# A change to a kernel

A Trainium2 kernel in Tile. Each change is traced through the code before it is run; then its result is given, and at the end why.

## The reference

~~~python
import math
import jax, jax.numpy as jnp
from jax import lax
import numpy as np
D_MODEL = 1024
BATCH = 1
SEQ = 2048
DEPTH = 1
MEM_LEN = 256
ATT_WIDTH = D_MODEL // 2
HEAD_DIM = 64
N_ATT_HEADS = ATT_WIDTH // HEAD_DIM
CONV_WIDTH = D_MODEL - ATT_WIDTH
CONV_K = 3
DILATED_PATTERNS = ((128, 1), (512, 4), (2048, 16))
N_MEM_HEADS = 4
MEM_HEAD_DIM = D_MODEL // N_MEM_HEADS
D_FF = 4 * D_MODEL
NORM_EPS = 1e-6
NEG_INF = -1e30
IN_COLS = 3 * ATT_WIDTH + 3 * CONV_WIDTH
kernel_name = "hybrid_dilated_attn_shortconv_block"
def rms_norm(x, g):
    xf = x.astype(jnp.float32)
    y = xf * lax.rsqrt(jnp.mean(xf * xf, axis=-1, keepdims=True) + NORM_EPS)
    return (y * g.astype(jnp.float32)).astype(x.dtype)
def dilated_window_attention(q, k, v, window, dilation):
    b, s, h, e = q.shape
    steps = window // dilation
    span = steps * dilation
    s_pad = -(-s // span) * span
    nb = s_pad // span
    pad = ((0, 0), (0, s_pad - s), (0, 0), (0, 0))
    def blocks(t):
        return jnp.pad(t, pad).reshape(b, nb, steps, dilation, h, e)
    def with_prev(t):
        prev = jnp.pad(t, ((0, 0), (1, 0), (0, 0), (0, 0), (0, 0), (0, 0)))[:, :-1]
        return jnp.concatenate([prev, t], axis=2)
    qb = blocks(q)
    kk = with_prev(blocks(k))
    vv = with_prev(blocks(v))
    scale = 1.0 / math.sqrt(e)
    scores = jnp.einsum('bnqrhe,bnkrhe->bnrhqk', qb, kk).astype(jnp.float32) * scale
    i = jnp.arange(steps)[:, None]
    j = jnp.arange(2 * steps)[None, :]
    band = (j >= i) & (j <= i + steps)
    has_prev = (jnp.arange(nb) > 0)[:, None, None]
    valid = band[None] & (has_prev | (j[None] >= steps))
    scores = jnp.where(valid[None, :, None, None], scores, NEG_INF)
    lse = jax.nn.logsumexp(scores, axis=-1)
    p = jnp.exp(scores - lse[..., None]).astype(v.dtype)
    o = jnp.einsum('bnrhqk,bnkrhe->bnqrhe', p, vv)
    o = o.reshape(b, s_pad, h, e)[:, :s]
    lse = jnp.transpose(lse, (0, 1, 4, 2, 3)).reshape(b, s_pad, h)[:, :s]
    return o, lse
def short_gated_conv(bg, cg, xc, conv_w):
    u = cg * xc
    up = jnp.pad(u, ((0, 0), (CONV_K - 1, 0), (0, 0)))
    s = u.shape[1]
    conv = sum(up[:, tap:tap + s] * conv_w[tap] for tap in range(CONV_K))
    return bg * conv
def hybrid_mixer(h, w_in, conv_w, g_attn_out, g_conv_out, w_out):
    b, s, _ = h.shape
    proj = h @ w_in
    q, k, v, bg, cg, xc = jnp.split(proj, 6, axis=-1)
    q = q.reshape(b, s, N_ATT_HEADS, HEAD_DIM)
    k = k.reshape(b, s, N_ATT_HEADS, HEAD_DIM)
    v = v.reshape(b, s, N_ATT_HEADS, HEAD_DIM)
    outs, lses = [], []
    for window, dilation in DILATED_PATTERNS:
        o, lse = dilated_window_attention(q, k, v, window, dilation)
        outs.append(o)
        lses.append(lse)
    mix_w = jax.nn.softmax(jnp.stack(lses, axis=0), axis=0)
    attn = jnp.einsum('pbsh,pbshe->bshe', mix_w, jnp.stack(outs, axis=0).astype(jnp.float32))
    attn = attn.astype(h.dtype).reshape(b, s, ATT_WIDTH)
    conv = short_gated_conv(bg, cg, xc, conv_w)
    merged = jnp.concatenate([rms_norm(attn, g_attn_out), rms_norm(conv, g_conv_out)], axis=-1)
    return merged @ w_out
def memory_cross_attention(h, mem_n, w_q_mem, w_kv_mem, w_o_mem):
    b, s, _ = h.shape
    q = (h @ w_q_mem).reshape(b, s, N_MEM_HEADS, MEM_HEAD_DIM)
    kv = mem_n @ w_kv_mem
    k, v = jnp.split(kv, 2, axis=-1)
    k = k.reshape(b, MEM_LEN, N_MEM_HEADS, MEM_HEAD_DIM)
    v = v.reshape(b, MEM_LEN, N_MEM_HEADS, MEM_HEAD_DIM)
    scores = jnp.einsum('bshe,bmhe->bhsm', q, k).astype(jnp.float32) / math.sqrt(MEM_HEAD_DIM)
    p = jax.nn.softmax(scores, axis=-1).astype(v.dtype)
    o = jnp.einsum('bhsm,bmhe->bshe', p, v).reshape(b, s, D_MODEL)
    return o @ w_o_mem
def squared_relu_mlp(h, w_up, w_down):
    a = jax.nn.relu(h @ w_up)
    return (a * a) @ w_down
def setup_inputs(seed: int = 0) -> dict:
    key = jax.random.key(seed)
    ks = jax.random.split(key, 17)
    f32 = jnp.float32
    def dense(k, fan_in, shape, gain=1.0):
        return jax.random.normal(k, shape, f32) * (gain * fan_in ** -0.5)
    def gain(k, n):
        return 1.0 + 0.02 * jax.random.normal(k, (n,), f32)
    return {
        "x": jax.random.normal(ks[0], (BATCH, SEQ, D_MODEL), f32),
        "mem": jax.random.normal(ks[1], (BATCH, MEM_LEN, D_MODEL), f32),
        "g_mix": gain(ks[2], D_MODEL),
        "w_in": dense(ks[3], D_MODEL, (D_MODEL, IN_COLS)),
        "conv_w": dense(ks[4], CONV_K, (CONV_K, CONV_WIDTH)),
        "g_attn_out": gain(ks[5], ATT_WIDTH),
        "g_conv_out": gain(ks[6], CONV_WIDTH),
        "w_out": dense(ks[7], D_MODEL, (D_MODEL, D_MODEL), 0.5),
        "g_xattn": gain(ks[8], D_MODEL),
        "g_mem": gain(ks[9], D_MODEL),
        "w_q_mem": dense(ks[10], D_MODEL, (D_MODEL, D_MODEL)),
        "w_kv_mem": dense(ks[11], D_MODEL, (D_MODEL, 2 * D_MODEL)),
        "w_o_mem": dense(ks[12], D_MODEL, (D_MODEL, D_MODEL), 0.5),
        "g_mlp": gain(ks[13], D_MODEL),
        "w_up": dense(ks[14], D_MODEL, (D_MODEL, D_FF)),
        "w_down": dense(ks[15], D_FF, (D_FF, D_MODEL), 0.5),
        "g_final": gain(ks[16], D_MODEL),
    }
def reference(x, mem, g_mix, w_in, conv_w, g_attn_out, g_conv_out, w_out,
              g_xattn, g_mem, w_q_mem, w_kv_mem, w_o_mem,
              g_mlp, w_up, w_down, g_final):
    for _ in range(DEPTH):
        x = x + hybrid_mixer(rms_norm(x, g_mix), w_in, conv_w, g_attn_out, g_conv_out, w_out)
        x = x + memory_cross_attention(rms_norm(x, g_xattn), rms_norm(mem, g_mem),
                                       w_q_mem, w_kv_mem, w_o_mem)
        x = x + squared_relu_mlp(rms_norm(x, g_mlp), w_up, w_down)
    return rms_norm(x, g_final)
_drawn_inputs = setup_inputs
def setup_inputs(seed=0):
    import zlib
    import numpy as np
    out = dict(_drawn_inputs(seed))
    spreads = {}
    factors = {'g_mix': 3.424,
     'g_attn_out': 8.0,
     'g_conv_out': 8.0,
     'g_xattn': 8.0,
     'g_mem': 8.0,
     'g_mlp': 4.941,
     'g_final': 2.866}
    for name, (base, spread) in spreads.items():
        noise = np.random.default_rng([zlib.crc32(name.encode()), seed]).standard_normal(out[name].shape)
        drawn = base * np.exp(spread * noise) if base else spread * noise
        out[name] = __import__('jax').numpy.asarray(drawn.astype(out[name].dtype))
    for name, factor in factors.items():
        out[name] = (out[name] * factor).astype(out[name].dtype)
    return out
~~~

## The kernel

This version passes the check below. Parts that the changes do not touch are left out, as marked.

~~~python
import concourse.bass as bass
from concourse import mybir
F32 = mybir.dt.float32
F32R = mybir.dt.float32r
AF = mybir.ActivationFunctionType
OP = mybir.AluOpType
AX = mybir.AxisListType
PSUM = bass.MemoryType.PSUM
T, D, FF, J = 2048, 1024, 4096, 256
KC = D // 128
NTB = T // 512
HT = 1024
EPS = 1e-6
NEG = -1e30
NPAGE, NW, NS = 20, 6, 10
def f(ap):
    return ap.bitcast(F32)
class Later:
    def __init__(self):
        self.t, self.n, self.todo = 0, 0, []
    def at(self, d, fn, *args):
        self.todo.append((self.t + d, self.n, fn, args))
        self.n += 1
    def tick(self):
        self.t += 1
        due = sorted(x for x in self.todo if x[0] <= self.t)
        self.todo = [x for x in self.todo if x[0] > self.t]
        for _, _, fn, args in due:
            fn(*args)
    def flush(self):
        while self.todo:
            self.tick()
def body(tc, a, out):
    with tc.manual_schedule():
        _body(tc, a, out)
def _body(tc, a, out):
    nc = tc.nc
    pe, dve, act, pool, sp = nc.tensor, nc.vector, nc.scalar, nc.gpsimd, nc.sync
    cp = tc.alloc_tile_pool(name="const", bufs=1)
    dp = tc.alloc_tile_pool(name="dram", bufs=1, space=bass.MemoryType.DRAM)
    mp = tc.alloc_tile_pool(name="main", bufs=1)
    pp = tc.alloc_tile_pool(name="psum", bufs=1, space=PSUM)
    lt = Later()
    later, tick = lt.at, lt.tick
    def page(shape, dt=F32):
        return mp.tile(shape, dt, name="pg", tag="pg", bufs=NPAGE)
    def w4(shape, dt=F32):
        return mp.tile(shape, dt, name="w4", tag="w4", bufs=NW)
    def s2(shape, dt=F32):
        return mp.tile(shape, dt, name="s2", tag="s2", bufs=NS)
    def bank(shape=(128, 512)):
        return pp.tile(list(shape), F32, name="ps", tag="ps", bufs=8)
    def const(name, shape):
        t = cp.tile(shape, F32, name=name)
        sp.dma_start(t, a[name])
        return t
    vd = dp.tile([3, T, 512], F32, name="vd")
    qkd = dp.tile([4, 4, 128, T], F32, name="qkd")
    bgd = dp.tile([NTB, 128, 4, 512], F32, name="bgd")
    ud = dp.tile([2, 128, 4, 512], F32, name="ud")
    cvd = dp.tile([4, 128, T], F32, name="cvd")
    atd = dp.tile([4, 128, T], F32, name="atd")
    x1d = dp.tile([KC, 128, T], F32, name="x1d")
    aqd = dp.tile([2, 2, 128, 4, 512], F32, name="aqd")
    wbd = dp.tile([2, 2, 128, 4, 512], F32, name="wbd")
    ptd = dp.tile([2, 2, 2, 128, 4, 512], F32, name="ptd")
    x2d = dp.tile([KC, 128, T], F32, name="x2d")
    memd = dp.tile([128, KC, J], F32, name="memd")
    mzd = dp.tile([4, 2, 3, 2, T], F32, name="mzd")
    btd = dp.tile([4, 3, 2, T], F32, name="btd")
    def split(hi, lo, src, eng=None):
        act.activation(hi, src, AF.Copy)
        (eng or dve).tensor_tensor(lo, src, f(hi), OP.subtract)
    def mm3(ps, items):
        n = len(items)
        for i, (wh, wl, xh, xl) in enumerate(items):
            pe.matmul(ps, wh, xh, start=i == 0, stop=False)
            pe.matmul(ps, wh, xl, start=False, stop=False)
            pe.matmul(ps, wl, xh, start=False, stop=i == n - 1)
    def rsqrt(dst, src, n, width):
        tmp = cp.tile([128, 32], F32, name="tmp", bufs=2)
        ms, s, r, t = (tmp[:, i * n:(i + 1) * n] for i in range(4))
        dve.tensor_scalar(ms, src, 1.0 / width, EPS, OP.mult, OP.add)
        act.activation(s, ms, AF.Sqrt)
        dve.reciprocal(r, s)
        dve.tensor_tensor(t, r, r, OP.mult)
        dve.tensor_tensor(t, t, ms, OP.mult)
        dve.tensor_scalar(t, t, -0.5, 1.5, OP.mult, OP.add)
        dve.tensor_tensor(dst, r, t, OP.mult)
    def rows(acc, to=None):
        n = acc.shape[1] // 128
        if to is None:
            to = cp.tile([128, 4], F32, name="rsum", bufs=3)[:, :n]
        tp = bank()[:, :n * 128]
        for j in range(n):
            pe.transpose(tp[:, j * 128:j * 128 + 128], acc[:, j * 128:j * 128 + 128], ident)
        dve.tensor_reduce(to, tp.rearrange("p (j c) -> p j c", c=128), op=OP.add, axis=AX.X)
        return to
    def rows_pe(acc):
        st = bank()
        n = acc.shape[1] // 128
        for j in range(n):
            pe.matmul(st[:, j:j + 1], acc[:, j * 128:j * 128 + 128], ones, start=True, stop=True)
        return st[:, :n]
    def bcast(r):
        rb = bank()
        n = r.shape[1]
        for j in range(n):
            pe.transpose(rb[:, j * 128:j * 128 + 128], r[:, j:j + 1].to_broadcast([128, 128]), ident)
        return rb[:, :n * 128]
    def rvec():
        return cp.tile([128, 8], F32, name="rvec", bufs=4)
    def addsq(acc, c, eng=None):
        if acc is None:
            acc = s2([128, c.shape[1]])
            act.activation(acc, c, AF.Square)
            return acc
        sq = s2([128, c.shape[1]])
        act.activation(sq, c, AF.Square)
        (eng or pool).tensor_tensor(acc, acc, sq, OP.add)
        return acc
    class Weights:
        def __init__(self, srcs, deep):
            self.srcs, self.deep, self.raw, self.hl = srcs, deep, {}, {}
        def load(self, i):
            if i >= len(self.srcs) or i in self.raw:
                return
            i -= i % 2
            t = page([128, 2, KC, 128])
            for j in range(2):
                self.raw[i + j] = t[:, j]
                sp.dma_start(t[:, j], self.srcs[i + j].rearrange("p (k c) -> p k c", k=KC))
        def split(self, i):
            if i < len(self.srcs) and i not in self.hl:
                self.load(i)
                self.hl[i] = w4([128, KC, 128], F32R), w4([128, KC, 128], F32R)
                for j, e in enumerate((dve if i else pool, pool)):
                    split(*(t_[:, 4 * j:4 * j + 4] for t_ in (*self.hl[i], self.raw[i])), e)
        def get(self, i):
            for d in range(2 + self.deep):
                self.split(i + d)
            for d in range(2, 7):
                self.load(i + d)
            return self.hl[i]
    order = (1, 2, 6, 7, 4, 5, 3)
    QUAD = [(0, 0), (0, 1), (1, 0), (1, 1)]
    DST = {1: (0, 0), 2: (0, 0), 6: (0, 1), 7: (1, 1), 4: (1, 0), 5: (1, 1), 3: (0, 1)}
    DONE = (2, 4, 5, 3)
    KIND = dict(enumerate(["vg", "ux", "qk"] * 2 + [None] * 2 + ["w", "w", "s", "s", "o", "o"] + ["up", "down"] * 8, -2))
    NS_ = len(KIND) - 2
    KEEP = {g: kd in ("ux", "qk", "up") or g == 1 for g, kd in KIND.items()}
    BQ = {g: {} for g in KIND}
    WQ, WP, OP_, S2_, TS, C = {}, {}, {}, {}, {}, {}
    LOOK = 4
    WHOLE = {(g, p) for g in range(-2, 12) if KIND[g] and (g == -2) for p in ((4, 5) if g == -2 else (2, 4))}
    bk, pss, OUT = {}, {}, {}
    WSUM = ({3: (-2, -1, 4, 5), 2: (-2, -1, 4, 5), 1: (14, 15, 16, 17), 4: (18, 19, 20, 21)},
            {3: (-2, -1, 2, 4), 2: (-2, 0, 3, 5), 1: (10, 13, 14, 17), 4: (18, 19, 20, 21)})
    OSUM = ({3: (0, 1, 2, 3), 2: (0, 1, 2, 3), 4: (6, 7, 8, 9), 1: (10, 11, 12, 13)},
            {3: (7, 7, 8, 8), 4: (11, 11, 12, 12), 1: (15, 15, 16, 16)})
    def w_load(g, i, j):
        WQ[g, i, j] = t_ = page([128, 4, 512])
        kd = KIND[g]
        if kd == "s":
            for m in range(4):
                t0 = g % 2 * HT + i * 512 + m * 128
                sp.dma_start(t_[:, m].rearrange("p (k c) -> p k c", k=4),
                             x1d[4 * j:4 * j + 4, :, t0:t0 + 128].rearrange("k p c -> p k c"))
        elif kd == "o":
            sp.dma_start(t_, wbd[i, j])
        else:
            src, r = {"vg": ("w_in", 0), "ux": ("w_in", 8), "qk": ("w_in", 16), "w": ("w_out", 0)}.get(kd, ("w_" + kd, (g - 12) // 2 % 4 * 8))
            if kd == "w":
                j = 1 - j
            sp.dma_start(t_, a[src][r + 4 * i:r + 4 * i + 4, :, j * 512:j * 512 + 512].rearrange("m p c -> p m c"))
    def w_src(g, p, m):
        return S2_[m] if p in (6, 3) else WQ[g, *{1: (0, 0), 2: (0, 1), 7: (0, 0), 4: (1, 1), 5: (1, 0)}[p]][:, m]
    def w_hi(n):
        g, r = divmod(n, 28)
        p, m = order[r // 4], r % 4
        if (g, p) in WHOLE:
            return
        src = w_src(g, p, m)
        if KIND[g] == "vg" and m > 1:
            WP[n] = t_ = page([128, 2, 4, 256], F32R) if m == 2 else WP[n - 1]
            hi, lo = (t_[:, l, :, m % 2 * 128:m % 2 * 128 + 128] for l in range(2))
            src = src.rearrange("p (k c) -> p k c", k=4)
        else:
            WP[n] = t_ = w4([128, 2, 4, 128], F32R)
            hi, lo = (t_[:, l].rearrange("p k c -> p (k c)") for l in range(2))
        act.activation(hi, src, AF.Copy)
        WP["lo", n] = lo, src, hi
    def w_lo(n, eng):
        if (n // 28, order[n % 28 // 4]) in WHOLE:
            return
        lo, src, hi = WP.pop(("lo", n))
        eng.tensor_tensor(lo, src, f(hi), OP.subtract)
    def w_sum(g, i, m):
        a11, a12, a21, a22 = (WQ[g, i_, j][:, m] for i_, j in QUAD)
        eng = pool if g == 6 and m > 1 else dve
        if i == 3:
            eng.tensor_tensor(a11, a11, a21, OP.subtract)
        if i == 2:
            S2_[m] = s2([128, 512])
            eng.tensor_tensor(S2_[m], a22, a11, OP.subtract)
        if i == 1:
            dve.tensor_tensor(a21, a21, a22, OP.add)
        if i == 4:
            dve.tensor_tensor(S2_[m], a12, S2_[m], OP.subtract)
    def o_sum(g, i, k):
        b11, b12, b21, b22 = (BQ[g][q][:, k] for q in QUAD)
        if g == -2:
            x, kx, y, op, to = {3: (b22, 4, b12, OP.subtract, b12), 2: (b11, 0, b12, OP.add, b11),
                                4: (b21, 4, b11, OP.subtract, b21), 1: (b22, 4, b11, OP.subtract, b11)}[i]
            dve.scalar_tensor_tensor(to, x, g_mix[:, kx + k:kx + k + 1], y, op0=OP.mult, op1=op)
            return
        if KEEP[g]:
            x, y, op = {3: (b12, b11, OP.subtract), 4: (b21, b12, OP.subtract), 1: (b22, b12, OP.subtract)}[i]
            to = TS[g, i, k] = s2([128, 512])
        else:
            x, y, op, to = {3: (b22, b12, OP.subtract, b12), 2: (b11, b12, OP.add, b11),
                            4: (b21, b11, OP.subtract, b21), 1: (b22, b11, OP.subtract, b11)}[i]
        dve.tensor_tensor(to, x, y, op)
    def o_src(g, p, k):
        if KEEP[g] and p in (7, 4, 5):
            return TS[g, {7: 3, 4: 4, 5: 1}[p], k]
        q = ({1: (0, 0), 2: (1, 0), 6: (0, 1), 3: (1, 1)} if KEEP[g] else
             {1: (0, 0), 2: (1, 0), 6: (0, 0), 7: (0, 1), 4: (1, 0), 5: (0, 0), 3: (1, 1)})[p]
        return BQ[g][q][:, k]
    def o_hi(o, k):
        g, r = divmod(o, 7)
        p = order[r]
        if (g, p) in WHOLE:
            return
        if k == 0:
            OP_[o] = [page([128, 4, 512], F32R) for l in range(2)]
        src = o_src(g, p, k)
        hi, lo = (OP_[o][l][:, k] for l in range(2))
        gk = {1: k, 2: 4 + k, 3: 4 + k}.get(p) if g == -2 else None
        if gk is None:
            act.activation(hi, src, AF.Copy)
        else:
            act.activation(hi, src, AF.Copy, scale=g_mix[:, gk:gk + 1])
        OP_["lo", o, k] = lo, src, hi, gk
    def o_lo(o, k, eng):
        if (o // 7, order[o % 7]) in WHOLE:
            return
        lo, src, hi, gk = OP_.pop(("lo", o, k))
        if gk is None:
            eng.tensor_tensor(lo, src, f(hi), OP.subtract)
        else:
            eng.scalar_tensor_tensor(lo, src, g_mix[:, gk:gk + 1], f(hi), op0=OP.mult, op1=OP.subtract)
    plan, post = {}, {}
    def put(n, *job):
        plan.setdefault(n, []).append(job)
    def after(n, *job):
        post.setdefault(n, []).append(job)
    def w_eng(n):
        g = n // 28
        if g == -2:
            return dve if n in (V0 + 13, V0 + 15, V0 + 17) else pool
        return dve if n % 4 == 1 and (KIND[g] in ("ux", "up", "down") and g != 19 or g == 10) else pool
    steps = [n for n in range(-56, NS_ * 28) if KIND[n // 28]]
    W0, V0 = 6 * 28, -56
    def w_at(n):
        if W0 <= n < W0 + 4:
            return W0 + (-2, -1, 0, 0)[n - W0], W0 + (-1, 0, 0, 1)[n - W0]
        if V0 + 8 <= n < V0 + 12:
            return (V0 + 7 + (n - V0 - 8) // 2,) * 2
        return n - LOOK, n - LOOK + 1
    def o_at(n, k):
        if n == V0:
            return n - 4, n - 4
        if n == V0 + 8:
            return (V0 + 6 + k // 2,) * 2
        return n - 4 + k // 2, n - 3 + k // 2
    for n in steps:
        put(w_at(n)[0], w_hi, n)
        if n % 4 == 0:
            for k in range(4):
                put(o_at(n, k)[0], o_hi, n // 4, k)
    put(V0 + 4, lambda: x_half())
    for n in steps:
        put(w_at(n)[1], w_lo, n, w_eng(n))
        if n % 4 == 0:
            for k in range(4):
                put(o_at(n, k)[1], o_lo, n // 4, k, dve)
    for g in KIND:
        if KIND[g]:
            for fn, tab in ((w_sum, WSUM[KEEP[g]]), (o_sum, OSUM[KEEP[g]])):
                for i, ds in tab.items():
                    for m, d in enumerate(ds):
                        if g == 6 and i in (2, 3):
                            d = (1, 2, 4, 5)[m] if fn is w_sum else (3, 3, 4, 4)[m]
                        if g == -2 and i in (2, 3):
                            d = (6 if fn is w_sum else 5) + m // 2
                        if g == -2 and fn is o_sum and i == 4:
                            d = 8 + m
                        put(28 * g + d, fn, g, i, m)
        if KIND[g] and g + 1 < NS_ and KIND[g + 1]:
            for d, q in ((13, (0, 0)), (19, (1, 1)), (21, (1, 0)), (22, (0, 1))):
                after(28 * g + d, w_load, g + 1, *q)
    def ahead(n):
        for fn, *args in plan.pop(n, ()):
            fn(*args)
    def behind(n):
        for fn, *args in post.pop(n, ()):
            fn(*args)
    def done(n):
        g, r = divmod(n, 28)
        OUT[KIND[g]](g, order[r // 4], r % 4, pss.pop(n))
    def step(n, prev=True):
        if prev:
            done(n - 1)
        ahead(n)
        pss[n] = mlp_mm(n)
        behind(n)
        tick()
    def mlp_mm(n, cols=slice(0, 512), mid=None):
        r = n % 28
        p, m = order[r // 4], r % 4
        if cols.start == 0:
            if p in (1, 2, 5):
                bk[p, m] = bank()
        ps = bk[{6: 1, 7: 1, 4: 1, 3: 5}.get(p, p), m][:, cols]
        if (n // 28, p) in WHOLE:
            return whole_mm(n, p, m, ps)
        wt, o = WP[n], OP_[n // 4]
        if KIND[n // 28] == "vg" and m > 1:
            for t in range(2):
                ts = slice((2 * m - 4 + t) * 128, (2 * m - 3 + t) * 128)
                for k in range(4):
                    for j, (l, x) in enumerate(((0, 0), (0, 1), (1, 0))):
                        pe.matmul(ps[:, t * 256:t * 256 + 256], o[x][:, k, ts], wt[:, l, k],
                                  start=t == k == j == 0 and p in (1, 2, 5), stop=k == 3 and j == 2, skip_group_check=True)
            return ps
        for k in range(4):
            for j, (l, x) in enumerate(((0, 0), (0, 1), (1, 0))):
                pe.matmul(ps, wt[:, l, k], o[x][:, k, cols], start=k == 0 and j == 0 and p in (1, 2, 5),
                          stop=k == 3 and j == 2, skip_group_check=True)
            if mid and k == 1:
                mid()
        return ps
    def whole_mm(n, p, m, ps):
        g = n // 28
        for t in range(2 if KIND[g] == "vg" and m > 1 else 1):
            for k in range(4):
                x, to = o_src(g, p, k), ps
                w = w_src(g, p, m)[:, k * 128:k * 128 + 128]
                if KIND[g] == "vg" and m > 1:
                    b = 2 * m - 4 + t
                    qi = {2: (0, 1), 4: (1, 1), 5: (1, 0)}[p]
                    w, x = x[:, b * 128:b * 128 + 128], WQ[g, *qi][:, 2:4, k * 128:k * 128 + 128]
                    to = ps[:, t * 256:t * 256 + 256].rearrange("p (j c) -> p j c", j=2)
                pe.matmul(to, w, x, start=t == k == 0 and p in (1, 2, 5), stop=k == 3, skip_group_check=True)
        return ps
    def half(hf, j):
        return slice(hf * HT + j * 512, hf * HT + j * 512 + 512)
    acc_ = {}
    def square(key, y, eng):
        sq = s2([128, 512])
        act.activation(sq, y, AF.Square)
        if key not in acc_:
            acc_[key] = sq
        else:
            later(1, eng.tensor_tensor, acc_[key], acc_[key], sq, OP.add)
    def dma(dst, src):
        sp.dma_start(dst, src)
    XH = [{}, {}]
    BQ.update({-1: XH[0], 0: XH[0], 1: XH[1], 2: XH[1], 3: XH[1]})
    XR, rx, rbx = BQ[-2], {}, {}
    def h_load(to, hf, i, j):
        to[i, j] = page([128, 4, 512])
        sp.dma_start(to[i, j], a["xT"][:, 4 * i:4 * i + 4, half(hf, j)])
    WQ[-2, 0, 0] = page([128, 4, 512])
    XR[0, 0] = page([128, 4, 512])
    g_mix = cp.tile([128, KC], F32, name="g_mix")
    sp.dma_start(WQ[-2, 0, 0][:, 0], a["w_in"][0, :, :512])
    for k in range(4):
        sp.dma_start(XR[0, 0][:, k], a["xT"][:, k, :512])
        if k == 0:
            sp.dma_start(g_mix, a["g_mix"])
    for m in range(1, 4):
        sp.dma_start(WQ[-2, 0, 0][:, m], a["w_in"][m, :, :512])
    ones = cp.tile([128, 1], F32, name="ones")
    dve.memset(ones, 1.0)
    dummy = cp.tile([128, 1], F32, name="dummy")
    act.activation(dummy, ones, AF.Sqrt)
    WQ[-2, 0, 1] = page([128, 4, 512])
    sp.dma_start(WQ[-2, 0, 1][:, 0], a["w_in"][0, :, 512:])
    h_load(XR, 0, 1, 0)
    for m in range(1, 4):
        sp.dma_start(WQ[-2, 0, 1][:, m], a["w_in"][m, :, 512:])
    h_load(XR, 0, 0, 1)
    h_load(XR, 0, 1, 1)
    w_load(-2, 1, 0)
    WQ[-2, 1, 1] = page([128, 4, 512])
    for m in range(4):
        sp.dma_start(WQ[-2, 1, 1][:, m], a["w_in"][4 + m, :, 512:])
    ident = const("ident", [128, 128])
    g_ac = const("g_ac", [128, KC])
    g_x = const("g_xattn", [128, KC])
    g_mem = const("g_mem", [128, KC])
    g_mlp = const("g_mlp", [128, KC])
    g_fin = const("g_final", [128, KC])
    cw = const("conv_w", [128, 4, 3])
    r1 = cp.tile([128, 16], F32, name="r1")
    r1s = cp.tile([128, 16], F32, name="r1s")
    ss2 = cp.tile([128, 16], F32, name="ss2")
    rc = cp.tile([128, 16], F32, name="rc")
    X01 = XR[0, 1]
    def x_half():
        XR[0, 1] = page([128, 4, 512])
        for k in range(4):
            act.activation(XR[0, 1][:, k], X01[:, k], AF.Copy, scale=g_mix[:, k:k + 1])
    def h_sq(hf, i, j, k):
        x = XH[1][i, j] if hf else X01 if (i, j) == (0, 1) else XR[i, j]
        square(("x", hf, j), x[:, k], pool)
    def h_rows(hf, j):
        st = rows(acc_["x", hf, j])
        rx[hf, j] = rvec()
        rsqrt(rx[hf, j][:, :4], st, 4, D)
    def h_rb(hf, j):
        rbx[hf, j] = s2([128, 512])
        act.activation(rbx[hf, j], bcast(rx[hf, j][:, :4]), AF.Copy)
    def h_scale(hf, i, j, k):
        x = XH[hf][i, j][:, k]
        dve.scalar_tensor_tensor(x, x, g_mix[:, 4 * i + k:4 * i + k + 1], rbx[hf, j], op0=OP.mult, op1=OP.mult)
    def h_sum(hf, k):
        b11, b12, b21, b22 = (XH[hf][q][:, k] for q in QUAD)
        dve.tensor_tensor(b12, b22, b12, OP.subtract)
        dve.tensor_tensor(b12, b11, b12, OP.add)
    def store_v(b, i, vs):
        a_, rr = divmod(b, 4)
        cs = slice(i * 256, i * 256 + 256)
        sp.dma_start(vd[2, b * 128:b * 128 + 128, cs], vs)
        sp.dma_start(vd[1].rearrange("(n rr a u) c -> rr a n u c", n=4, rr=4, a=4)[rr, a_][:, :, cs], vs)
        sp.dma_start(vd[0].rearrange("(n r u) c -> r n u c", n=16, r=16)[b][:, :, cs], vs)
    def vg_out(g, p, m, ps):
        i, j = DST[p]
        if (g, i, j) not in C:
            C[g, i, j] = page([128, 4, 512])
        c = C[g, i, j][:, m]
        if p in (1, 6, 7, 4):
            act.activation(c, ps, AF.Copy)
        else:
            dve.tensor_tensor(c, ps, c, OP.add)
        if p in DONE:
            later(9 if g < 0 and p == 2 else 1, vg_done, g, i, j, m)
    def vg_done(g, i, j, m):
        hf = (g + 2) // 3
        c = C[g, i, j]
        if m < 2:
            if hf == 0:
                dve.tensor_tensor(c[:, m], c[:, m], rbx[0, j], OP.mult)
            if m == 1:
                later(1, dma, bgd[2 * hf + j, :, 2 * i:2 * i + 2], c[:, 0:2])
            return
        for t in range(2):
            b = 2 * m - 4 + t
            vs = c[:, m, t * 256:t * 256 + 256]
            if hf == 0:
                act.activation(vs, vs, AF.Copy, scale=rx[0, j][:, b:b + 1])
            later(1, store_v, hf * 8 + j * 4 + b, i, vs)
    for i, j, ds in ((0, 0, (2, 2, 3, 3)), (1, 0, (6, 6, 7, 7)), (1, 1, (8, 8, 9, 9)), (0, 1, (10, 10, 11, 11))):
        for k in range(4):
            after(V0 + ds[k], h_sq, 0, i, j, k)
    for d, fn, j in ((10, h_rows, 0), (11, h_rb, 0), (13, h_rows, 1), (14, h_rb, 1)):
        after(V0 + d, fn, 0, j)
    for hf, n, q in ((0, V0, {(0, 0): 12, (1, 0): 16, (1, 1): 19, (0, 1): 21}),
                     (1, 0, {(0, 0): 5, (1, 0): 7, (1, 1): 15, (0, 1): 17})):
        for (i, j), d in q.items():
            after(n + d, h_load, XH[hf], hf, i, j)
        for i, j, ds in ((0, 0, (17, 18, 19, 20)), (1, 0, (21, 22, 23, 24)), (1, 1, (26, 26, 27, 27)), (0, 1, (28, 28, 29, 30))):
            for k in range(4):
                after(n + ds[k], h_scale, hf, i, j, k)
        for k in range(4):
            after(n + 29 + k, h_sum, hf, k)
    for i, j, d in ((0, 0, 8), (1, 0, 10), (1, 1, 18), (0, 1, 20)):
        for k in range(4):
            after(d + k // 2, h_sq, 1, i, j, k)
    for d, fn, j in ((15, h_rows, 0), (16, h_rb, 0), (24, h_rows, 1), (25, h_rb, 1)):
        after(d, fn, 1, j)
    U, BG, CY = {}, {}, {}
    def ux_out(g, p, m, ps):
        hf = (g + 1) // 3
        i, j = DST[p]
        if i == 0 or j:
            if (g, i, j) not in C:
                C[g, i, j] = page([128, 4, 512])
            c = C[g, i, j][:, m]
        if p in (1, 6, 7):
            act.activation(c, ps, AF.Copy)
        elif p == 4:
            c = C[g, 0, 0][:, m]
# ... lines 496 to 504 left out
    def qk_split(g, i, j, m, src):
        if m % 2 == 0:
            bk["k"] = page([128, 2, 2, 512], F32R)
        t_ = bk["k"][:, m % 2]
        act.activation(t_[:, 0], src, AF.Copy)
        later(1, dve.tensor_tensor, t_[:, 1], src, f(t_[:, 0]), OP.subtract)
        for l in range(2):
            later(1 + l, dma, qkd[m, 2 * i + l, :, half(g // 3, j)], f(t_[:, l]))
    def qk_out(g, p, m, ps):
        i, j = DST[p]
        if p == 4:
            qk_split(g, i, j, m, ps)
            return
        if (g, i, j) not in C:
            C[g, i, j] = page([128, 4, 512])
        c = C[g, i, j][:, m]
# ... lines 521 to 526 left out
    def u_load(j):
        U[0, j] = page([128, 4, 512])
        sp.dma_start(U[0, j], ud[j])
    def bg_load(hf, j):
        BG[hf, j] = page([128, 4, 512])
        sp.dma_start(BG[hf, j], bgd[2 * hf + j])
    def u_edge():
        U["e"] = [None] * 4
        for c in range(4):
            if c % 2 == 0:
                t_ = s2([128, 2, 2, 128])
                dve.memset(t_[:, :, :, 0:1], 0.0)
            dve.tensor_copy(t_[:, c % 2, :, 1:128], U[1, 1][:, c].rearrange("p (r u) -> p r u", u=128)[:, 2:4, 0:127])
            U["e"][c] = t_[:, c % 2].rearrange("p r u -> p (r u)")
# ... lines 541 to 545 left out
        before = U[(tb - 1) // 2, (tb - 1) % 2][:, c] if tb else U["e"][c]
# ... lines 547 to 554 left out
    def conv_tap(y, u, before, w):
        n = before.shape[1]
        dve.scalar_tensor_tensor(y[:, n:], u[:, :512 - n], w, y[:, n:], op0=OP.mult, op1=OP.add)
        dve.scalar_tensor_tensor(y[:, :n], before, w, y[:, :n], op0=OP.mult, op1=OP.add)
    def conv_rows(tb):
        rsqrt(rc[:, tb * 4:tb * 4 + 4], rows(acc_["c", tb]), 4, 512)
    for n, fn, *args in ((57, u_load, 0), (57, u_load, 1), (58, bg_load, 0, 1), (80, bg_load, 1, 0), (95, bg_load, 1, 1),
                         (111, u_edge), (106, u_load, 0), (108, bg_load, 0, 0)):
        after(n, fn, *args)
    for (hf, j), ds in {(0, 1): (60, 63, 66, 70), (1, 0): (85, 88, 91, 94), (1, 1): (103, 105, 107, 109),
                        (0, 0): (117, 118, 119, 121)}.items():
# ... lines 566 to 568 left out
    def mem_load(src):
        mem["x"] = page([128, KC, J])
        sp.dma_start(mem["x"], src)
    def mk(k):
        return mem["x"][:, k]
    def mem_sum(k):
        mem["acc"] = addsq(mem.get("acc"), mk(k), dve)
    def mem_rows():
        st = rows(mem["acc"])
        mem["r"] = rvec()
        rsqrt(mem["r"][:, :2], st, 2, D)
    def mem_scale(k):
        if k == 0:
            mem["rb"] = bcast(mem["r"][:, :2])
        dve.scalar_tensor_tensor(mk(k), mk(k), g_mem[:, k:k + 1], mem["rb"], op0=OP.mult, op1=OP.mult)
        if k == 7:
            later(2, dma, memd, mem["x"])
    def mem_pages():
        mem["hl"] = [page([128, KC, J], F32R) for l in range(2)]
    def mem_split(k):
        split(mem["hl"][0][:, k], mem["hl"][1][:, k], mk(k), pool)
    WS2 = Weights([a["w_kv"][i] for i in range(8)] + [a["w_qT"][i] for i in range(8)], True)
    for n, fn, *args in ((32, mem_load, a["memT"]), (40, mem_rows), (94, mem_load, memd), (98, mem_pages),
                         (98, WS2.load, 0), (106, WS2.load, 2), (109, WS2.load, 4), (108, WS2.split, 0), (109, WS2.split, 1)):
        after(n, fn, *args)
    for k in range(KC):
        after(34 + k // 2, mem_sum, k)
# ... lines 596 to 602 left out
    K, QT, VT = {}, {}, {}
    def load_q(pr):
        for h in range(2):
            QT[pr, 2, h] = t_ = page([128, T], F32R)
            for l in range(2):
                sp.dma_start(f(t_[l * 64:l * 64 + 64]), qkd[pr, l, h * 64:h * 64 + 64])
# ... lines 609 to 623 left out
    def load_k(pr, h, i):
        K[pr, h, i] = t_ = page([128, T], F32R)
        src = qkd[pr, 2 + i, h * 64:h * 64 + 64]
        sp.dma_start(f(t_[0:64]), src)
        if pr:
            sp.dma_start(f(t_[64:128]), src)
    def dup_k(h, i):
        dve.tensor_copy(K[0, h, i][64:128], f(K[0, h, i][0:64]))
    def load_v(pr, pat):
        VT[pr, pat] = t_ = page([128, 16, 128])
        sp.dma_start(t_, vd[pat].rearrange("(b q) c -> q b c", q=128)[:, :, pr * 128:pr * 128 + 128])
# ... lines 635 to 639 left out
    QO = (0, 2, 4, 6, 8, 9, 11, 13)
    def halves(t_, pat):
        if pat == 1:
            return t_.rearrange("p (a h u) -> p h a u", a=4, h=2)
        return t_.rearrange("p (r h u) -> p h r u", r=16, h=2)
    def first(pat, b):
        return pat == 2 or (pat == 1 and b < 4) or (pat == 0 and b == 0)
    def qk(i):
        pr, pat, b = units[i]
        if pat == 2 and b == 0:
            stat[pr] = cp.tile([128, 2, 96], F32, name="stat", bufs=2)
# ... lines 651 to 658 left out
        kj = {(1, 10): 0, (1, 13): 1, (0, 1): 2, (0, 4): 3}.get((pat, b))
        if kj is not None and pr < 3:
            load_k(pr + 1, kj // 2, kj % 2)
        S = bank()
        Sm = s2([128, 512])
        P = s2([128, 512])
# ... lines 665 to 705 left out
    def kblocks(i):
        pr, pat, b = units[i]
        if first(pat, b):
            return [(0, b)]
        return [(0, b - 4 if pat == 1 else b - 1), (1, b)]
    def tr(i):
        kbs = kblocks(i)
        pt = bank()
        t_ = s2([128, 2, 2, 128])
        for j, (half, _) in enumerate(kbs):
            for h in range(2):
                pe.transpose(pt[:, j * 256 + h * 128:j * 256 + h * 128 + 128],
                             PR[i][:, h * 256 + half * 128:h * 256 + half * 128 + 128], ident)
        w = 256 * len(kbs)
        dve.tensor_copy(t_.rearrange("p i h q -> p (i h q)")[:, :w], pt[:, :w])
        PTT[i] = t_
    def pv(i):
# ... lines 723 to 729 left out
        V = VT[pr, pat]
# ... lines 731 to 746 left out
    def comb_t(pr):
        cb["s"] = ts_ = w4([128, 2, 128])
        for i in range(2):
            tp = bank()[:96, :128]
            pe.transpose(tp, stat[pr][:, i], ident)
            dve.tensor_copy(ts_[:96, i], tp)
    def comb_st(pr):
        ts_ = cb["s"]
        for i in range(2):
            d = mzd[pr, i]
            for h in range(2):
                sp.dma_start(d[0, h].rearrange("(r b u) -> b r u", r=16, b=16), ts_[h * 16:h * 16 + 16, i])
                sp.dma_start(d[1, h].rearrange("(a b u) -> b a u", a=4, b=16), ts_[32 + h * 16:48 + h * 16, i])
            sp.dma_start(d[2].rearrange("h (b q) -> (h b) q", b=16), ts_[64:96, i])
    def comb_ld(pr):
        cb["w"] = w4([128, 14, 32])
        for i in range(2):
            sp.dma_start(cb["w"][:, i * 3:i * 3 + 3],
                         mzd[pr, i].rearrange("p h t -> p (h t)").rearrange("p (g c) -> g p c", c=32))
# ... lines 766 to 782 left out
    def comb_bt(pr):
        sp.dma_start(btd[pr].rearrange("p h t -> p (h t)").rearrange("p (g c) -> g p c", c=32), cb["w"][:, 6:9])
    def comb_tb(pr, tb, eng, bts):
        ts = slice(tb * 512, tb * 512 + 512)
        N = [NT[pr, i] for i in range(3)]
        n = 0
        for i in range(3):
            for x, y, op in ((N[i], bts[i], OP.mult), (N[0], N[i][:, ts], OP.add))[:2 if i else 1]:
                x = x[:, ts]
                if pr == 3:
                    later(n if tb else n // 2, eng.tensor_tensor, x, x, y, op)
                else:
                    eng.tensor_tensor(x, x, y, op)
                n += 1
    def comb_ldb(pr, tb, eng, d1, d2):
        ts = slice(tb * 512, tb * 512 + 512)
        b01 = w4([128, 2, 512])
        b2 = (s2 if pr == 3 else w4)([128, 512])
        bts = [b01[:, 0], b01[:, 1], b2]
        for h in range(2):
            hs = slice(h * 64, h * 64 + 64)
            sp.dma_start(b01[hs], btd[pr, 0:2, h, ts].unsqueeze(0).to_broadcast([64, 2, 512]))
            sp.dma_start(b2[hs], btd[pr, 2, h:h + 1, ts].to_broadcast([64, 512]))
        later(d1, comb_tb, pr, tb, eng, bts)
        if pr < 3 or tb > 1:
            later(d2, dma, atd[pr, :, ts], NT[pr, 0][:, ts])
    def combine(pr):
        last = pr == 3
        eng = dve if last else pool
        for d, fn in zip((1, 1, 4) if last else (1, 2, 4), (comb_t, comb_st, comb_ld)):
            later(d, fn, pr)
        for i in range(3):
            later((4, 5, 5)[i] if last else 8 + 2 * i, comb_w, pr, i, eng)
# ... lines 816 to 822 left out
    def y_load(i, tb):
        yb[i, tb] = d = {"y": page([128, 4, 512])}
        n = 4 if i or tb > 1 else 3
        ts = slice(tb * 512, tb * 512 + 512)
        sp.dma_start(d["y"][:, :n], (atd, cvd)[i][:n, :, ts].rearrange("k p t -> p k t"))
        d["k"] = [d["y"][:, k] for k in range(n)]
        if n == 3:
            d["k"].append(NT[3, 0][:, ts])
        if i:
            d["r"] = rc[:, tb * 4:tb * 4 + 4]
    def y_sum(i, tb):
        d = yb[i, tb]
        acc = None
        for k in range(4):
            acc = addsq(acc, d["k"][k], dve)
        d["acc"] = acc
    def y_rows(i, tb):
        d = yb[i, tb]
        st = rows_pe(d["acc"])
        d["r"] = rvec()[:, :4]
        rsqrt(d["r"], st, 4, 512)
    def y_rb(i, tb):
        d = yb[i, tb]
        d["rb"] = bcast(d["r"])
    def y_k(i, tb, k):
        d = yb[i, tb]
        dve.scalar_tensor_tensor(d["y"][:, k], d["k"][k], g_ac[:, 4 * i + k:4 * i + k + 1], d["rb"],
                                 op0=OP.mult, op1=OP.mult)
    def y_scale(i, tb, t0, step=0):
        later(t0, y_rb, i, tb)
        for k in range(4):
            later(t0 + step * k, y_k, i, tb, k)
    A = {}
# ... lines 856 to 882 left out
    def mem_proj(t, w, KV, eng):
        ps = bank()[:, :J]
        mm3(ps, [(w[0][:, k], w[1][:, k], mem["hl"][0][:, k], mem["hl"][1][:, k]) for k in range(KC)])
        split(KV[0][:, t], KV[1][:, t], ps, eng)
# ... lines 887 to 905 left out
    WS = Weights([a["w_kv"][i] for i in range(8, 16)] + [a["w_o"][i] for i in range(8)], True)
    for i in range(len(units) + 4):
        if i % 2 == 0:
            for fn, d in ((qk, 0), (tr, 2), (pv, 4)):
                for u in (i - d, i - d + 1):
                    if (2 if fn is qk else 0) <= u < len(units):
                        fn(u)
                        if fn is pv and units[u][1:] == (0, 15):
                            combine(units[u][0])
        if i == 192 - 40:
# ... lines 916 to 929 left out
    R = {}
    def r_load(g, i, j):
        R[g, i, j] = page([128, 4, 512])
        ts = half(g % 2, j)
        sp.dma_start(R[g, i, j], a["xT"][:, 4 * i:4 * i + 4, ts] if g < 8 else
                     x1d[4 * i:4 * i + 4, :, ts].rearrange("k p t -> p k t"))
    def x1_rows(tb, acc):
        st = rows_pe(acc)
        rsqrt(r1[:, tb * 4:tb * 4 + 4], st, 4, D)
        dve.tensor_scalar(r1s[:, tb * 4:tb * 4 + 4], r1[:, tb * 4:tb * 4 + 4], -1.0 / 16, None, OP.mult)
        dve.tensor_scalar(r1[:, tb * 4:tb * 4 + 4], r1[:, tb * 4:tb * 4 + 4], 1.0 / 16, None, OP.mult)
    def x2_rows(tb, acc):
        rows(acc, ss2[:, tb * 4:tb * 4 + 4])
    def res_out(g, p, m, ps):
        t = g % 2
        i, j = DST[p]
        y = R[g, i, j][:, m]
        dve.tensor_tensor(y, ps, y, OP.add)
        if p in DONE:
            square((g, j), y, pool)
            if m == 3:
                later(1, dma, (x1d if g < 8 else x2d)[4 * i:4 * i + 4, :, half(t, j)].rearrange("k p t -> p k t"), R[g, i, j])
            if (p, m) in ((4, 3), (3, 3)):
                later(3, x1_rows if g < 8 else x2_rows, 2 * t + j, acc_[g, j])
    PT = {}
    def b_load(g, i, j):
        BQ[g][i, j] = page([128, 4, 512])
        sp.dma_start(BQ[g][i, j], aqd[i, j] if g < 10 else ptd[g - 10, i, j])
    def soft_out(g, p, m, ps):
        i, j = DST[p]
        if (g, i, j) not in C:
            C[g, i, j] = page([128, 4, 512])
        P = C[g, i, j][:, m]
# ... lines 963 to 966 left out
        sm = cp.tile([128, 8], F32, name="small", bufs=6)
# ... lines 968 to 979 left out
    def soft_norm(P2, sm):
        dve.reciprocal(sm[:, 6:8], sm[:, 4:6])
        for h in range(2):
            dve.tensor_scalar(P2[:, h], P2[:, h], sm[:, 6 + h:7 + h], None, OP.mult)
    def soft_t(g, i, j, m, P):
        pt = bank((128, 4, 128))
        for k in range(4):
            pe.transpose(pt[:, k], P[:, k * 128:k * 128 + 128], ident)
        if m == 0:
            PT[g, j, i] = page([128, 4, 512])
        act.activation(PT[g, j, i][:, :, m * 128:m * 128 + 128], pt, AF.Copy)
        if m == 3:
            later(1, dma, ptd[g - 8, j, i], PT[g, j, i])
    X, Y = [{}, {}], {}
    ssr = {}
    FIN = 14
    def x_load(hf, i, j):
        X[hf][i, j] = page([128, 4, 512])
        sp.dma_start(X[hf][i, j], x2d[4 * i:4 * i + 4, :, half(hf, j)].rearrange("k p t -> p k t"))
    def x_rs(hf):
        ssr[hf] = rvec()
        rsqrt(ssr[hf], ss2[:, hf * 8:hf * 8 + 8], 8, D)
    def x_rb(hf, j):
        ssr["rb", hf, j] = bcast(ssr[hf][:, j * 4:j * 4 + 4])
    def x_scale(hf, j, k):
        x = X[hf][k // 4, j][:, k % 4]
        dve.scalar_tensor_tensor(x, x, g_mlp[:, k:k + 1], ssr["rb", hf, j], op0=OP.mult, op1=OP.mult)
    def x_sum(hf, k):
        b11, b12, b21, b22 = (X[hf][i, j][:, k] for i, j in QUAD)
        dve.tensor_tensor(b12, b22, b12, OP.subtract)
        dve.tensor_tensor(b12, b11, b12, OP.add)
    def y_in(hf, i, j):
        Y[hf, i, j] = page([128, 4, 512])
        sp.dma_start(Y[hf, i, j], x2d[4 * i:4 * i + 4, :, half(hf, j)].rearrange("k p t -> p k t"))
    def up_out(g, p, m, ps):
        i, j = DST[p]
        if (g, i, j) not in C:
            BQ[g + 1][i, j] = C[g, i, j] = page([128, 4, 512])
        c = C[g, i, j][:, m]
# ... lines 1019 to 1027 left out
    def fin_rows(hf, j):
        st = rows(acc_["y", hf, j])
        ssr["f", hf, j] = rvec()
        rsqrt(ssr["f", hf, j][:, :4], st, 4, D)
    def fin_rb(hf, j):
        ssr["fb", hf, j] = bcast(ssr["f", hf, j][:, :4])
    def fin_m(hf, j, k):
        y = Y[hf, k // 4, j][:, k % 4]
        dve.scalar_tensor_tensor(y, y, g_fin[:, k:k + 1], ssr["fb", hf, j], op0=OP.mult, op1=OP.mult)
        if k % 4 == 3:
            sp.dma_start(out[k - 3:k + 1, :, half(hf, j)].rearrange("k p t -> p k t"), Y[hf, k // 4, j])
    def final(hf, j):
        later(1, fin_rows, hf, j)
        d = 2 if hf else FIN
        later(d, fin_rb, hf, j)
        for k in range(KC):
            later(d + 1 + (k // 2 if hf else k), fin_m, hf, j, k)
    def down_out(g, p, m, ps):
        q, hf = (g - 12) // 2 % 4, (g - 12) // 8
        i, j = DST[p]
        y = Y[hf, i, j][:, m]
        dve.tensor_tensor(y, ps, y, OP.add)
        if q == 3 and p in DONE:
            square(("y", hf, j), y, dve if hf and j and p == 3 else pool)
            if (p, m) in ((4, 3), (3, 3)):
                later(1, final, hf, j)
            if hf == 1 and j == 1:
                act.activation(y, y, AF.Copy, scale=g_fin[:, 4 * i + m:4 * i + m + 1])
# ... lines 1056 to 1059 left out
    def y_put(i, tb):
        BQ[6 + tb // 2][1 - i, tb % 2] = yb[i, tb]["y"]
# ... lines 1062 to 1074 left out
    XLD = {(0, 0): 4, (1, 0): 6, (1, 1): 12, (0, 1): 13}
    XSC = {(0, 0): (9, 11, 13, 15), (1, 0): (20, 21, 22, 23), (1, 1): (21, 22, 23, 24), (0, 1): (27, 28, 29, 30)}
# ... lines 1077 to 1093 left out
    B = {}
# ... lines 1095 to 1153 left out
    def last_mm(h, mid=None):
        cs = slice(h * 256, h * 256 + 256)
        y = Y[1, 0, 1][:, 3, cs]
        dve.tensor_tensor(y, mlp_mm(n, cs, mid), y, OP.add)
        act.activation(sq[h], y, AF.Square)
    def last_rows(h):
        st = bk["st"]
        for j in range(2):
            c = 2 * h + j
            pe.matmul(st[:, c:c + 1], acc_["y", 1, 1][:, c * 128:c * 128 + 128], ones, start=True, stop=False)
            pe.matmul(st[:, c:c + 1], sq[h][:, j * 128:j * 128 + 128], ones, start=False, stop=True)
        rsqrt(rv[h][:, :2], st[:, 2 * h:2 * h + 2], 2, D)
    def last_rb(h):
        rbp[h] = bcast(rv[h][:, :2])
        act.activation(rbs[h], rbp[h], AF.Copy)
    def last_out(h, *work):
        cs = slice(h * 256, h * 256 + 256)
        hs = slice(HT + 512 + h * 256, HT + 768 + h * 256)
        for (i, j), eng in work:
            for m in (2 * j, 2 * j + 1):
                y = Y[1, i, 1][:, m, cs]
                if (i, m) == (0, 3):
                    dve.scalar_tensor_tensor(y, y, g_fin[:, 3:4], rbp[h], op0=OP.mult, op1=OP.mult)
                else:
                    eng.tensor_tensor(y, y, rbs[h] if eng is pool else rbp[h], OP.mult)
            k = 4 * i + 2 * j
            sp.dma_start(out[k:k + 2, :, hs].rearrange("k p t -> p k t"), Y[1, i, 1][:, 2 * j:2 * j + 2, cs])
# ... lines 1181 to 1199 left out
    def feat(m):
        return np.ascontiguousarray(m.reshape(-1, 128, m.shape[1]).transpose(1, 0, 2))
    def mtiles(w):
        k, m = w.shape
        return np.ascontiguousarray(w.reshape(k // 128, 128, m // 128, 128).transpose(2, 1, 0, 3)
                                    .reshape(m // 128, 128, k))
    def col(g):
        return np.ascontiguousarray(g.reshape(-1, 128).T)
# ... lines 1208 to 1223 left out
    def mask(qi, ki, kb, cur):
        ok = ((kb == cur - 1) & (ki >= qi)) | ((kb == cur) & (ki <= qi))
        return np.where(ok, np.float32(0), np.float32(NEG)).astype(np.float32)
# ... lines 1227 to 1239 left out
def kernel(**inputs):
# ... lines 1241 to 1246 left out
    aps = {n: nc.dram_tensor(n, v.shape, mybir.dt.from_np(v.dtype), kind="ExternalInput").ap()
           for n, v in arrays.items()}
    out = nc.dram_tensor("out_0_dram", (KC, 128, T), F32, kind="ExternalOutput").ap()
# ... lines 1250 to 1257 left out
~~~

## The check

Each version is built for the chip and then run in the instruction-level simulator with its race detector on. The run must end, and the outputs must be finite and agree with the reference within bounds. A version can fail by a data race, a semaphore race, a deadlock, NaN or inf, wrong values, a read of memory that it has not written, or a refusal by the build. The simulator fills memory that was never written with NaN and refuses most reads of bytes that still belong to an earlier tile. Tile gives a tile its slot at its first write; tiles of one tag take their slots in the order in which the code first writes them, while other ready work may be reordered; a deadlock over slots is found when the kernel is built.

## Change 1, to the kernel above

~~~diff
--- before.py
+++ after.py
@@ -152,7 +152,7 @@
     BQ = {g: {} for g in KIND}
     WQ, WP, OP_, S2_, TS, C = {}, {}, {}, {}, {}, {}
     LOOK = 4
-    WHOLE = {(g, p) for g in range(-2, 12) if KIND[g] and (g == -2) for p in ((4, 5) if g == -2 else (2, 4))}
+    WHOLE = {(g, p) for g in range(-2, 12) if KIND[g] for p in ((4, 5) if g == -2 else (2, 4))}
     bk, pss, OUT = {}, {}, {}
     WSUM = ({3: (-2, -1, 4, 5), 2: (-2, -1, 4, 5), 1: (14, 15, 16, 17), 4: (18, 19, 20, 21)},
             {3: (-2, -1, 2, 4), 2: (-2, 0, 3, 5), 1: (10, 13, 14, 17), 4: (18, 19, 20, 21)})
@@ -292,6 +292,8 @@
                     for m, d in enumerate(ds):
                         if g == 6 and i in (2, 3):
                             d = (1, 2, 4, 5)[m] if fn is w_sum else (3, 3, 4, 4)[m]
+                        if fn is o_sum and i == 4 and not KEEP[g] and (g, 2) in WHOLE:
+                            d += 3
                         if g == -2 and i in (2, 3):
                             d = (6 if fn is w_sum else 5) + m // 2
                         if g == -2 and fn is o_sum and i == 4:
~~~

### Trace

1. Hunk 1 drops `and (g == -2)`. `WHOLE` gains passes 2 and 4 for g = -1, 0, 1, 2, 3, 6..11; g = -2 keeps (4, 5). It touches `WP` tiles (tag w4, pages for vg), `OP_` pages, direct reads of `WQ`, `BQ`, `TS` (tag s2), and PSUM banks `bk[2, m]` and `bk[1, m]`. Hunk 2 moves `o_sum` i=4 three steps later where `not KEEP[g]` and (g, 2) is in `WHOLE`, so g = 6..11.

2. Are any split tiles still expected? `w_hi`, `w_lo`, `o_hi` and `o_lo` all return on `WHOLE` before storing or popping, and `mlp_mm` returns `whole_mm` before `WP[n], OP_[n // 4]`. For vg, m=2 and m=3 are skipped together, so `WP[n - 1]` is never missing.

3. Are the weights unchanged at the later read? Pass 2 takes `WQ[g,0,1]`, pass 4 `WQ[g,1,1]`. `w_sum` writes a11 (i=3), a21 (i=1) and `S2_`; a12 and a22 are only read. For g=1, m=2, pass 2, `qi` is (0,1) and the moving operand is `[:, 2:4, k*128:...]`, 2x128 columns into 256 of `ps`. Pass 4 uses (1,1). Both keys are in the dictionary.

4. PSUM: pass 2 has a fresh bank and `start=t == k == 0`. Its second 256 columns begin without start: the first matmul cleared the bank's bits, so they overwrite, which is the Trainium skill's PSUM rule. Pass 4 accumulates onto `bk[1, m]` with no start. Operands are fp32 SBUF on both sides, N at most 512, one bank. Values keep full precision instead of the hi/lo split.

5. Activations of KEEP groups. Pass 2 reads `BQ[g][1,0]`, which the KEEP branch of `o_sum` does not write; `h_sum` writes only b12. For g=-1, `h_scale` of (1,0) ends at V0+24 = -32, before step -24. Pass 4 reads `TS[g,4,k]`, written at 11, 11, 12, 12 (`OSUM[True]`), before step 16.

6. Non-KEEP groups: pass 2 reads b21 at steps 4..7. The old i=4 writes at 6, 7, 8, 9 would have changed b21 before the later matmuls. With `d += 3` they fall at 9, 10, 11, 12. Is b11 still right there? i=1 rewrites b11 at 10..13, and for each k the i=4 read at 9+k precedes the write at 10+k. Pass 4 starts at 16. The in-place order holds, and g=6's special i=2 times (3, 3, 4, 4) are earlier.

7. s2 slots (NS = 10). `S2_` holds 4 until the step 20s. `TS` 4 used to end with `o_lo` at 13..14; it now stays to PE step 19. `TS` 1 is written at 15, 15, 16, 16. That is 4+4+4 = 12 against 10. So DVE waits in `ahead(16)` until PE ends step 19. Does PE need DVE for 16..19? Passes at 16..19 need `WQ`, `TS` 4 and the ACT copies of pass 7; the last, `done(15)`, is issued before `ahead(16)`. ACT's `o_hi` of pass 5 waits for DVE, but only after that copy. The plain count closes as a stall.

8. Extra s2 holders. In g=0, `acc_["x",1,0]` lives from 8 to `h_rows` at 15: 4+4+1 leaves one slot, so the second `TS` 1 tile at 15 waits. PE transposes acc in `behind(15)` after pool's adds, without DVE, and frees it. `rsqrt` comes before the wait in `ahead(16)`, so `bcast` at 16 gets `rx`. It progresses, narrowly. The squares of j=1 from 18 can wait for step 19 without holding PE.

9. In g=2 the `conv` calls of (0, 1) are at 60, 63, 66, 70, next to the TS wait at 71. If the last square was issued at 70, its add comes at that tick and `conv_rows` frees acc; a square issued after 71 and read by PE before 75 would close a cycle. The lines in `conv` and its schedule are left out, so this is not decided.

10. Pages: each whole pass drops two `OP_` pages and keeps one source page a few steps longer. `WQ[g,0,1]` is already held to 21 by `w_sum` i=4. Growth is absent.

11. Forecast: the printed lines give no certain fault. The riskiest access is `TS[g,4,k]` held to step 19 with ten s2 slots; `done(15)` ahead of `ahead(16)` closes it, while a deadlock near the convolution remains possible.

Verdict before the run: it passes the check (chance of passing: 60 in 100).

### Result

The version passed the check.

## Why change 1 passed

A near version gave wrong values:

~~~text
output 0 (1, 2048, 1024): relative error 1.993e-01 (under 2e-2 is asked for); farthest at (0, 432, 494): 0.699526846408844 for 5.408583164215088
~~~

From that version to this one:

~~~diff
--- before.py
+++ after.py
@@ -153,5 +153,5 @@
     WQ, WP, OP_, S2_, TS, C = {}, {}, {}, {}, {}, {}
     LOOK = 4
-    WHOLE = {(g, p) for g in range(-2, 12) if KIND[g] and (g in (10,11)) for p in ((4, 5) if g == -2 else (2, 4))}
+    WHOLE = {(g, p) for g in range(-2, 12) if KIND[g] for p in ((4, 5) if g == -2 else (2, 4))}
     bk, pss, OUT = {}, {}, {}
     WSUM = ({3: (-2, -1, 4, 5), 2: (-2, -1, 4, 5), 1: (14, 15, 16, 17), 4: (18, 19, 20, 21)},
@@ -293,4 +293,6 @@
                         if g == 6 and i in (2, 3):
                             d = (1, 2, 4, 5)[m] if fn is w_sum else (3, 3, 4, 4)[m]
+                        if fn is o_sum and i == 4 and not KEEP[g] and (g, 2) in WHOLE:
+                            d += 3
                         if g == -2 and i in (2, 3):
                             d = (6 if fn is w_sum else 5) + m // 2
~~~

The most fragile place is b21 in the groups that are not `KEEP`. `o_sum` with i=4 overwrites it in place by b21 - b11, while the whole form of pass 2 now reads it directly at steps 4 to 7. The split form had copied b21 at steps 0 and 1 and subtracted at 1 and 2. With `d += 3` the writes fall at 9, 10, 11, 12, after the last read. They still precede the i=1 rewrites of b11 at 10 to 13, and pass 4 starts at 16.

The near version has `(g in (10,11))`, so pass 2 is whole in both "o" groups, but it lacks the move: i=4 stays at 6, 7, 8, 9. `step` issues `ahead(n)` before `mlp_mm(n)`, so the matmuls of m=2 read k=0 already reduced, and those of m=3 read k=0 and k=1. Code order makes this a legal order, so no race is reported: the values are finite and wrong, as "relative error 1.993e-01" says. The farthest point, token 432 and feature 494, likely fits pass 2's quadrant (0, 0) at m=3; the layout code is not printed. The deciding rule comes from the code: an in-place update must follow every direct read of the old value. `d += 3` alone in the near version was not run.

On a chip. No chip run of this version is shown, and a pass in the simulator leaves that open.

The trace in hindsight. Step 6 decided it: it names reads at 4..7 against writes at 6, 7, 8, 9, and the moved 9 to 12 ahead of the b11 rewrites. That is the near version's fault.

Step 10 is false in "keeps one source page a few steps longer" for pass 2: later reads hold b21 and `WQ[g, 0, 1]` past step 7 anyway. In pass 4 the weight page `WQ[g, 1, 1]` is kept to step 19, where `w_sum` i=1 ended its use at 17. In groups that are not `KEEP` the b21 page is kept to 19 as well, so two pages are; in `KEEP` groups the activation source is `TS[g, 4, k]`, four s2 tiles and no page. Step 8 left out `rbx[1, 0]`, an s2 tile that `h_rb` takes at step 16; its count for step 15 stands.

Step 9 rested on the left-out convolution lines. The pass settles that no slot cycle arises there or in g=0, so the second fault feared is absent from the passing version.

To carry over. When a matmul pass is switched from split copies to reading its source directly, compare its last read step with every in-place update of that source, counting that `ahead(n)` issues updates before step n's matmuls.
